# A change to a kernel

A Trainium2 kernel in raw Bass. Each change is traced through the code before it is run; then its result is given, and at the end why.

## The inputs

From the reference program:

~~~python
D_MODEL = 1024
BATCH = 1
SEQ = 256
DEPTH = 2
CTX_LEN = 256
GRID_W = 64
N_MOD = 9
D_FF = 2816
FFN_RES = 0.5
POOL_WIDTH = 256
POOL_WINDOWS = (2, 4, 8, 16)
POOL_GROUP = POOL_WIDTH // 4
DN_HEADS = 4
DN_DK = 64
DN_DV = 64
DN_CONV = 5
DN_CHUNK = 64
DN_QK = DN_HEADS * DN_DK
DN_VW = DN_HEADS * DN_DV
DN_CONV_CH = 2 * DN_QK + DN_VW
ATT_HEADS = 8
ATT_KV = 2
ATT_GROUP = ATT_HEADS // ATT_KV
ATT_HD = 64
ATT_BLOCK = 128
ROPE_BASE = 10000.0
N_BRANCH = 3
MIX_WIDTH = POOL_WIDTH + DN_VW + ATT_HEADS * ATT_HD
IN_SPLITS = (POOL_WIDTH, DN_CONV_CH, DN_VW, 4 * DN_HEADS,
             ATT_HEADS * ATT_HD, ATT_KV * ATT_HD, ATT_KV * ATT_HD, N_BRANCH * D_MODEL)
IN_COLS = POOL_WIDTH + DN_CONV_CH + DN_VW + 4 * DN_HEADS + ATT_HEADS * ATT_HD + 2 * ATT_KV * ATT_HD + N_BRANCH * D_MODEL
kernel_name = "hybrid_pool_deltanet_gqa_prefix_dit"
F32 = jnp.float32
_drawn_inputs = setup_inputs
def setup_inputs(seed: int = 0) -> dict:
    key = jax.random.key(seed)
    ks = iter(jax.random.split(key, 40))
    D = D_MODEL
    nrm = lambda shape, scale: jax.random.normal(next(ks), shape, F32) * scale
    gain = lambda shape: 1.0 + nrm(shape, 0.02)
    a_log = jnp.log(jax.random.uniform(next(ks), (DEPTH, 2, DN_HEADS), F32, 1.0, 16.0))
    dt = jnp.exp(jax.random.uniform(next(ks), (DEPTH, 2, DN_HEADS), F32, np.log(1e-3), np.log(1e-1)))
    dt_bias = dt + jnp.log(-jnp.expm1(-dt))
    w_branch = jnp.concatenate([nrm((DEPTH, POOL_WIDTH, D), POOL_WIDTH ** -0.5),
                                nrm((DEPTH, DN_VW, D), DN_VW ** -0.5),
                                nrm((DEPTH, ATT_HEADS * ATT_HD, D), (ATT_HEADS * ATT_HD) ** -0.5)], axis=1)
    return {
        "x": nrm((BATCH, SEQ, D), 1.0),
        "c": nrm((BATCH, D), 1.0),
        "ctx": nrm((BATCH, CTX_LEN, D), 1.0),
        "c_ctx": nrm((D,), 1.0),
        "w_ada": nrm((DEPTH, D, N_MOD * D), 0.5 * D ** -0.5),
        "b_ada": nrm((DEPTH, N_MOD * D), 0.02),
        "norm_ffn1": gain((DEPTH, D)),
        "w_ffn1_in": nrm((DEPTH, D, 2 * D_FF), D ** -0.5),
        "w_ffn1_out": nrm((DEPTH, D_FF, D), D_FF ** -0.5),
        "norm_mix": gain((DEPTH, D)),
        "w_in": nrm((DEPTH, D, IN_COLS), D ** -0.5),
        "pool_w": nrm((DEPTH, 4, POOL_GROUP, POOL_GROUP), POOL_GROUP ** -0.5),
        "pool_scale": gain((DEPTH, POOL_WIDTH)),
        "dn_conv": nrm((DEPTH, DN_CONV, DN_CONV_CH), DN_CONV ** -0.5),
        "dn_a_log": a_log,
        "dn_dt_bias": dt_bias,
        "dn_norm": gain((DEPTH, DN_DV)),
        "q_norm": gain((DEPTH, ATT_HD)),
        "k_norm": gain((DEPTH, ATT_HD)),
        "w_branch": w_branch,
        "w_out": nrm((DEPTH, D, D), D ** -0.5),
        "norm_ffn2": gain((DEPTH, D)),
        "w_ffn2_in": nrm((DEPTH, D, 2 * D_FF), D ** -0.5),
        "w_ffn2_out": nrm((DEPTH, D_FF, D), D_FF ** -0.5),
        "norm_final": gain((D,)),
    }
def setup_inputs(seed=0):
    import zlib
    import numpy as np
    out = dict(_drawn_inputs(seed))
    spreads = {}
    factors = {'norm_ffn1': 8.0,
     'norm_mix': 8.0,
     'pool_scale': 8.0,
     'dn_norm': 8.0,
     'q_norm': 8.0,
     'k_norm': 8.0,
     'norm_ffn2': 8.0,
     'norm_final': 2.794}
    for name, (base, spread) in spreads.items():
        noise = np.random.default_rng([zlib.crc32(name.encode()), seed]).standard_normal(out[name].shape)
        drawn = base * np.exp(spread * noise) if base else spread * noise
        out[name] = __import__('jax').numpy.asarray(drawn.astype(out[name].dtype))
    for name, factor in factors.items():
        out[name] = (out[name] * factor).astype(out[name].dtype)
    return out
~~~

## The kernel

This version passes the check below. Parts that the changes do not touch are left out, as marked.

~~~python
from contextlib import ExitStack
import numpy as np
import concourse.bass as bass
from concourse import mybir
F32 = mybir.dt.float32
F32R = mybir.dt.float32r
ACT = mybir.ActivationFunctionType
ALU = mybir.AluOpType
AXX = mybir.AxisListType.X
P = 128
D = 1024
KD = D // P
LAT, CTX = 256, 256
TOK = LAT + CTX
TT = TOK // P
# ... lines 16 to 21 left out
HD = 64
# ... lines 23 to 45 left out
assert 2 * sum(ADA_ROUNDS) == ADA_REST
V_ADA, V_N1, V_NM, V_N2, V_PS, V_CONV, V_DN, V_QN, V_KN = 0, 72, 80, 88, 96, 98, 128, 129, 130
N_VEC = 131
# ... lines 49 to 56 stand in the diff
SUM_POINTS, NORM_POINTS, LAST_POINTS = 3, 9, 2
LAST_UNITS = (4, 6)
Y_ORDER = (0, 1, 4, 5, 6, 7, 2, 3)
Y_EARLY = 6
# ... lines 61 to 76 stand in the diff
    if p < 0 or p + 1 >= len(gate_plan(l)):
        return range(0)
# ... lines 79 to 83 left out
def delta_point(l, w, i):
    return head_point(l, NAT[l]) + w * DELTA_POINTS + i
# ... lines 86 to 97 left out
def build_program(nc, a):
    with ExitStack() as ctx:
# ... lines 100 to 103 left out
        class Signal:
            def __init__(self, name, *per_layer):
                self.sem = sem(name)
                self.before = [sum(per_layer[:i]) for i in range(len(per_layer))]
            def at(self, layer, n):
                return self.before[layer] + n
# ... lines 110 to 118 left out
        ada = sb("ada", [P, 2, KD * P])
# ... lines 120 to 192 left out
        amT = sb("amT", [P, 16, P], at=s)
# ... lines 194 to 196 left out
        em = sb("em", [P, 2, 4, P], at=s)
        eg = sb("eg", [P, 2, 4, P], at=s)
        wT = sb("wT", [P, 2, TT, P], at=s)
# ... lines 200 to 203 left out
        beta = sb("beta", [P, TT, 8], at=s)
# ... lines 205 to 226 left out
        quads = [slice(q * QUAD, (q + 1) * QUAD) for q in range(P // QUAD)]
        def packed(h, q):
            r = quads[q]
            out = []
            for e in range(2):
                c = q * QUAD + e * SUB
                to = sub_pack[r, :].rearrange("p (i z t e) -> p e z t i", z=2, t=8, e=2)[:, e, :, 4 * h:4 * h + 4, :]
                old = amT[r, 4 * h:4 * h + 4, c:c + SUB].rearrange("p (o t) n -> p o t n", o=1)
                out.append((to, old.to_broadcast([QUAD, 2, 4, SUB]), minus_rows(e, r)))
            return out
        def sub_halves(r0, rows, c0, cols, row_step=SUB, col_step=1):
            return bass.AP(xm, 2 * P + r0 * SUB + c0, [[8 * P, P], [(SUB + 1) * SUB // 2, 2], [row_step, rows], [col_step, cols]])
        def sub_terms(at, left):
            if left:
                return bass.AP(xm, at, [[8 * P, P], [SUB, SUB // 2], [0, SUB // 2], [1, SUB // 2]])
            return bass.AP(xm, at, [[8 * P, P], [0, SUB // 2], [1, SUB // 2], [SUB, SUB // 2]])
        def turned_back(q, h):
            r = quads[q]
# ... lines 245 to 247 left out
        def t_mat(d, q):
            return tm[:, 8 * (1 - d) + q, :]
# ... lines 250 to 266 stand in the diff
        s_const = sem("const_loaded")
        s_gain = sem("final_gain_loaded")
# ... lines 269 to 345 left out
        bact = Signal("beta_ready", 1, 1)
# ... lines 347 to 356 left out
        nvr = Signal("never_rounded", 1, 1)
        nev = Signal("g_rows_masked", 8, 8)
# ... lines 359 to 365 stand in the diff
        gendx = Signal("g_end_exp", 1, 1)
        zro = Signal("t_zeroed", 2, 2)
# ... lines 368 to 372 left out
        amr = Signal("a_halves_ready", 4, 4)
# ... lines 374 to 434 left out
        def root_cols(l, i):
            return sum(2 * norm_tok(l, j) // P for j in range(9 if i >= 9 else 0, i))
        def conv_tok(l, j):
            return LAT if l and QKV_TILES[j] < 2 else TOK
        def decays(l, n):
            return n + 1 if l == 0 else n // 4 * 2 + min(n % 4, 1) + 1
        def outputs(l, w, t):
            return 4 * w + t + 1 if l == 0 else 2 * w + t - 1
        def n_lat(l):
            return (TT, LAT // P)[l]
        def spread_bank(i):
            return (0, 1, 4, 5)[i % 4]
# ... lines 447 to 453 stand in the diff
            return ((1, 3, 3), (4, 5, 5))[l][which]
        @block.sync
        def _(sp):
# ... lines 457 to 476 left out
            def mix(l):
                b0, no = MIX_BASE[l], (TOK, LAT)[l]
                def store(g):
                    sp.wait_ge(gev.sem, gev.at(l, g + 1))
                    sp.dma_start(gate_sums[l, g, :, 0:no], ada[:, g % 2, 0:no]).then_inc(s_gst[g % 2], 16)
                def gates(i):
                    for j in range(2):
                        sp.wait_ge(s_gst[j], 16 * (N_GATE // 2 * l + (3 * i + 4 - j) // 2))
                    if i >= 4:
                        sp.wait_ge(mg.sem, mg.at(l, i - 3))
                    sp.dma_start(gate_in[:, i % 4, :, 0:no],
                                 gate_sums[l, 3 * i:3 * i + 3, :, 0:no].rearrange("g p n -> p g n")
                                 ).then_inc(s_gld[i % 4], 16)
# ... lines 490 to 523 left out
        def _(pool):
# ... lines 525 to 528 left out
            def link(ins):
                chain[0] += 1
                ins.then_inc(s_pool, 1)
                pool.wait_ge(s_pool, chain[0])
# ... lines 533 to 561 left out
            def load_c(f):
                if f:
                    pool.wait_ge(*tile_ready(2, KD - 1))
                pool.dma_start(c_wide[:, :, :], a["c_rows"].rearrange("(o s) n -> o s n", o=1)
                               .to_broadcast([P, 2, D])).then_inc(s_wide, 16)
            def load_ada(r, wait=True):
                for j in range(2):
                    if wait:
                        pool.wait_ge(s_adu, 4 * r + 2 * j - 2)
                    pool.dma_start(ada[:, j, :], a["w_ada_t"][ADA_FIRST - KD + 2 * r + j]).then_inc(s_ada[j], 16)
            def mixer_pool(l):
                for w in range(2):
# ... lines 574 to 579 left out
                    if w:
                        pool.wait_ge(op.sem, op.at(l, outputs(l, 0, 3)))
                    for i in range(4 if l == 0 else 2):
                        pool.wait_ge(ega.sem, ega.at(l, decays(l, 4 * w + i)))
# ... lines 584 to 592 left out
                        ins.then_inc(qdd.sem, 1)
                        pool.wait_ge(qdd.sem, qdd.at(l, decays(l, 4 * w + i)))
# ... lines 595 to 604 left out
                    for t in range(3):
# ... lines 606 to 610 left out
                        pool.wait_ge(qdd.sem, qdd.at(l, decays(l, 4 * w + 3)))
# ... lines 612 to 642 left out
        def _(act):
            chain = [0]
            def link(ins):
                chain[0] += 1
                ins.then_inc(s_act, 1)
                act.wait_ge(s_act, chain[0])
# ... lines 649 to 666 left out
            def norm(s, l, which, n):
# ... lines 668 to 678 left out
                act.activation(rms[:, 0:n // P], ps[:, 6, 0:n // P], ACT.Sqrt, bias=eps_col[:, 0:1],
                               scale=1.0 / D).then_inc(s_rt, 1)
                if s == 0:
                    act.wait_ge(s_adad, 1)
                    act.activation(ada_rows[0:2, :, :], ps[0:2, 2:4, :], ACT.Copy).then_inc(s_adr, 1)
# ... lines 684 to 686 left out
                for k in range(KD):
                    act.wait_ge(s_t, KD * part(s) + k + 1)
                    if which == 3:
                        act.activation(out_t[:, k, :], buf_a[:, k % 2, 0:n], ACT.Identity,
                                       scale=nfin[:, k:k + 1]).then_inc(s_fin, 1)
# ... lines 692 to 694 left out
                    for i, cols in halves(n):
                        last = act.activation(buf_b[:, k % 2, cols], buf_a[:, k % 2, cols], ACT.Identity,
                                              bias=mod[:, l, 3 * which * KD + k, i:i + 1],
                                              scale=gain[:, l, which, k, i:i + 1])
                    link(last)
                    act.activation(h_hi[:, k, 0:n], buf_b[:, k % 2, 0:n], ACT.Copy).then_inc(s_hhi, 1)
                    if k == KD - 3 and s in FFN_STAGE:
                        casts(2, 4)
            def split_norm(s, l, which):
# ... lines 704 to 711 left out
                def root(p):
                    t = part_tiles(s, p, TOK)
                    act.wait_ge(s_sum, part(s, p) + 1)
                    act.activation(rms[:, t], ps[:, 6 + p, t], ACT.Sqrt, bias=eps_col[:, 0:1],
                                   scale=1.0 / D).then_inc(s_rt, 1)
                def shift(p, k):
# ... lines 718 to 721 left out
                    act.activation(norm_slot(k)[:, c], norm_slot(k)[:, c], ACT.Identity,
                                   bias=mod[:, l, 3 * which * KD + k, 1 - p:2 - p],
                                   scale=gain[:, l, which, k, 1 - p:2 - p]).then_inc(s_act, 1)
                def upper(p, k):
                    c = part_cols(s, p, TOK)
                    act.wait_ge(s_act, shifted[k])
                    act.activation(h_hi[:, k, c], norm_slot(k)[:, c], ACT.Copy).then_inc(s_hhi, 1)
# ... lines 729 to 751 left out
            def ffn(f):
                n = n_tok(f)
                b0, p0 = FFN_BASE[f], f * KF
                def finish(q, j):
# ... lines 756 to 758 left out
                    def upper():
                        act.wait_ge(s_mul, p0 + q + 1)
                        act.activation(a_hi[:, q, 0:n], buf_b[:, j, 0:n], ACT.Copy).then_inc(s_ahi, 1)
# ... lines 762 to 792 left out
            def mixer_act(l):
                b0, no = MIX_BASE[l], (TOK, LAT)[l]
                act.wait_ge(s_mixw, 16 * (l + 1))
                act.activation(ba_hi[:, :], ba_raw[:, :], ACT.Copy).then_inc(bah.sem, 1)
# ... lines 797 to 817 left out
                def take_tokens(n):
# ... lines 819 to 821 left out
                    act.activation(dst, ps[:, n - 5, 0:tok].rearrange("p (t n) -> p t n", n=P),
                                   ACT.Copy).then_inc(tke.sem, 1)
# ... lines 824 to 836 left out
                def roots(lo, hi):
# ... lines 838 to 843 left out
                    act.activation(rms[:, plain:end], ps[:, bank, plain:end], ACT.Sqrt, bias=eps_col[:, 0:1],
                                   scale=1.0 / HD).then_inc(hrt.sem, 1)
                def gate_sum(g):
                    act.wait_ge(s_pe, b0 + GATE_BLOCK + g + 1)
                    if l or g >= 2:
                        act.wait_ge(s_gst[g % 2], 16 * (N_GATE // 2 * l + g // 2))
                    act.activation(ada[:, g % 2, 0:no], ps[:, 6 + g % 2, 0:no], ACT.Copy).then_inc(gev.sem, 1)
                def gates(p):
                    for g in gates_finished(l, p):
                        gate_sum(g)
                        block(GATE_BLOCK + g + 3)
                def y_upper(j):
                    k = Y_ORDER[j]
                    act.activation(a_hi[:, KD + k, 0:no], y[:, k, 0:no], ACT.Copy).then_inc(yhi.sem, 1)
                for n in range(N_PROJ + 3):
# ... lines 859 to 862 left out
                    if n == 5:
                        act.wait_ge(bap.sem, bap.at(l, 1))
                        act.activation(ba_rowsT[0:16, :], ps[0:16, 6, :], ACT.Copy).then_inc(bat.sem, 1)
# ... lines 866 to 887 left out
                act.activation(beta[:, :, :], ba[:, :, 0:8], ACT.Sigmoid).then_inc(bact.sem, 1)
                act.wait_ge(s_bar, 16 * (l + 1))
                act.activation(neg_a[:, :], ba_rows[:, 8:16], ACT.Exp).then_inc(naa.sem, 1)
# ... lines 891 to 893 left out
                act.activation(ident_r, ident, ACT.Copy).then_inc(nvr.sem, 1)
# ... lines 895 to 900 left out
                for s in range(no // LAT):
                    act.wait_ge(pl1.sem, pl1.at(l, s + 1))
                    act.activation(pooled[:, s, :, :], ps[:, 4, :].rearrange("p (t n) -> p t n", t=2),
                                   ACT.Copy).then_inc(pl2.sem, 1)
# ... lines 905 to 912 left out
                for n in range(N + 1):
# ... lines 914 to 919 left out
                    if n >= 1:
# ... lines 921 to 924 left out
                        act.activation(probT[:, (n - 1) % 2, keys], ps[:, 2 + (n - 1) % 2, keys],
                                       ACT.Copy).then_inc(pte.sem, 1)
# ... lines 927 to 930 left out
                for j in range(4):
                    act.wait_ge(ntp.sem, ntp.at(l, j + 1))
                    dst = (k_nat, vd_nat)[j // 2]
                    act.activation(dst[:, :, (j % 2) * P:(j % 2 + 1) * P],
                                   ps[:, j % 2, :].rearrange("p (t n) -> p t n", t=TT), ACT.Copy).then_inc(nte.sem, 1)
                act.wait_ge(gct.sem, gct.at(l, 1))
                act.activation(g_exp[:, :, :, :], g_cum[:, :, :, :], ACT.Exp).then_inc(gex.sem, 1)
                act.wait_ge(gend.sem, gend.at(l, 1))
                act.activation(g_end[:, :, :, :], g_end[:, :, :, :], ACT.Exp)
                act.activation(g_state[:, :, :, :], g_state[:, :, :, :], ACT.Exp).then_inc(gendx.sem, 1)
                def decay_up(n):
                    i = n % 4
                    act.wait_ge(row.sem, row.at(l, n + 1))
                    if l == 0 or i < 2:
                        act.activation(decay_rows(i), ps[:, 2 + i % 2, :].rearrange("p (q n) -> p q n", q=4),
                                       ACT.Exp).then_inc(ega.sem, 1)
                def decay_mask(n):
# ... lines 948 to 972 stand in the diff
                    gates(delta_point(l, w, 1))
                    decay_up(4 * w + 3)
                    decay_mask(4 * w + 3)
                    ahead = gates_finished(l, delta_point(l, w, 2))
                    for g in ahead:
                        gate_sum(g)
                    pack(w, 0)
                    pack(w, 1)
                    for g in ahead:
                        block(GATE_BLOCK + g + 3)
                    gates(delta_point(l, w, 3))
                    late = gates_finished(l, delta_point(l, w, PREP_POINTS))
# ... lines 985 to 989 left out
                    for n in range(SPREAD, 2 * len(quads)):
                        to, back, half = turned_back(n // 2, n % 2)
                        last = act.activation(to, back, ACT.Copy, scale=half)
# ... lines 993 to 995 left out
                    for i in range(NL):
                        for h in range(2):
# ... lines 998 to 1000 left out
                            act.activation(um[:, 4 * h:4 * h + 4, :].rearrange("p q (i z c) -> p (q i) z c", z=2, c=b),
                                           solved_turned(b, h), ACT.Copy).then_inc(upd.sem, 1)
                        for g in late[-1:] if i == 0 else ():
                            block(GATE_BLOCK + g + 3)
                    for h in range(2):
                        for d in range(2):
                            act.wait_ge(fin.sem, fin.at(l, 4 * w + 2 * h + d + 1))
                            act.activation(u_mat(d)[:, 4 * h:4 * h + 4, :], t_bank(d, h), ACT.Copy).then_inc(uev.sem, 1)
                    for d in range(2):
                        act.wait_ge(wps.sem, wps.at(l, 2 * w + d + 1))
                        act.activation(wT[:, d, :, :], ps[:, 2 + d, :].rearrange("p (t n) -> p t n", t=TT),
                                       ACT.Copy).then_inc(wte.sem, 1)
                    for m in range(SCAN_POINTS):
# ... lines 1014 to 1019 stand in the diff
                gates(delta_point(l, 2, 0))
                roots(9, 11)
                gates(delta_point(l, 2, 1))
# ... lines 1023 to 1030 left out
                for i in range(KD):
# ... lines 1032 to 1035 left out
                    act.activation(a_hi[:, i, 0:no], buf_b[:, 0, 0:no], ACT.Copy).then_inc(mhi.sem, 1)
# ... lines 1037 to 1052 left out
        def _(vec):
            chain = [0]
            def link(ins):
                chain[0] += 1
                ins.then_inc(s_vec, 1)
                vec.wait_ge(s_vec, chain[0])
            def modulations(l, g0, g1):
                vec.wait_ge(s_const, 48)
                t0, t1 = g0 * KD, g1 * KD
# ... lines 1062 to 1086 left out
                vec.engine_nop().then_inc(s_mods, 1)
# ... lines 1088 to 1115 left out
            def split_norm(s):
# ... lines 1117 to 1122 left out
                def add(p, k):
# ... lines 1124 to 1149 left out
                def rest(p, k):
# ... lines 1151 to 1284 left out
            def mixer_vec(l):
# ... lines 1286 to 1291 left out
                def convolve(j):
# ... lines 1293 to 1297 left out
                    for i in range(TAPS):
# ... lines 1299 to 1305 left out
                        else:
                            vec.scalar_tensor_tensor(dst, src, w, dst, ALU.mult, ALU.add).then_inc(cnv.sem, 1)
                def gates(p):
                    for g in gates_finished(l, p - 1):
                        lower((g + 3) % RING, b0 + GATE_BLOCK + g + 3)
                for n in range(N_PROJ + 3):
                    if n >= RING:
                        lower(n % RING, b0 + n)
                    if n == 8:
# ... lines 1315 to 1319 left out
                        vec.tensor_tensor(gdt[:, :, :], ba[:, :, 8:16],
                                          ba_rows[:, 0:8].rearrange("p (o n) -> p o n", o=1)
                                          .to_broadcast([P, TT, 8]), ALU.add).then_inc(gab.sem, 1)
# ... lines 1323 to 1341 left out
                def rope(i):
# ... lines 1343 to 1349 left out
                    vec.tensor_tensor(dst, rms[:, 0:LAT], rms[:, LAT:TOK], ALU.add).then_inc(rop.sem, 1)
# ... lines 1351 to 1359 left out
                vec.wait_ge(bact.sem, bact.at(l, 1))
# ... lines 1361 to 1381 left out
                for n in range(N + 2):
# ... lines 1383 to 1395 left out
                        vec.tensor_copy(y[rows, 4 + t, cols], ps[rows, 4 + m % 2, 0:P]).then_inc(ate.sem, 1)
                    if n < N:
# ... lines 1398 to 1405 stand in the diff
                    sums = sub_sum.rearrange("p (i j) -> p i j", i=SUB)
                    t = sub_t.rearrange("p (i j) -> p i j", i=SUB)
                    link(vec.tensor_tensor(sums, raws[:, :, 0, :], raws[:, :, 1, :], ALU.add))
                    link(vec.tensor_scalar(sub_t, sub_sum, side_rows(1), None, ALU.mult))
                    link(vec.scalar_tensor_tensor(t, sub_sum.rearrange("p (i j) -> p j i", i=SUB), side_rows(0), t,
                                                  ALU.mult, ALU.add))
                    link(vec.tensor_tensor(sub_t, sub_t, low_mask, ALU.mult))
                    link(vec.tensor_copy(sub_t[:, 0:SUB * SUB:SUB + 1], ones[:, 0:SUB]))
                    gates(delta_point(l, w, PREP_POINTS - 1))
                    gates(delta_point(l, w, PREP_POINTS))
                    half = SUB // 2
                    for j in range(1, half - 1):
# ... lines 1418 to 1421 left out
                        link(vec.tensor_tensor(sub_halves(j + 1, rows, 0, j), sub_halves(j + 1, rows, 0, j), part, ALU.add))
# ... lines 1423 to 1426 left out
                    link(vec.tensor_reduce(made, terms, AXX, ALU.add))
# ... lines 1428 to 1434 left out
                    vec.engine_nop().then_inc(sbt.sem, 1)
                    vec.wait_ge(zro.sem, zro.at(l, w + 1))
                    for n in range(SPREAD):
# ... lines 1438 to 1441 left out
                vec.tensor_copy(g_cum[:, :, :, :], ps[:, 5, 0:2 * TT * 4].rearrange("p (d t h) -> p d t h", d=2, t=TT)
                                ).then_inc(gct.sem, 1)
                vec.wait_ge(gct.sem, gct.at(l, 1))
                totals = ps[:, 5, 32:64].rearrange("p (d t h) -> p d t h", d=2, t=TT)
                vec.tensor_scalar(g_minus[:, :, :, :], ps[:, 5, 0:2 * TT * 4].rearrange("p (d t h) -> p d t h", d=2, t=TT),
# ... lines 1447 to 1453 left out
                def scores_of(w, i):
                    d, h = i % 2, i // 2
                    cols = slice(2 * h * P, 2 * (h + 1) * P)
# ... lines 1457 to 1514 stand in the diff
                        for h in range(2):
# ... lines 1516 to 1518 left out
                        for h in range(2):
# ... lines 1520 to 1526 stand in the diff
                    for d in range(2):
                        vec.wait_ge(ups.sem, ups.at(l, 2 * w + d + 1))
# ... lines 1529 to 1535 stand in the diff
                        if t:
                            vec.wait_ge(ws.sem, ws.at(l, 3 * w + t))
                            for d in range(2):
                                tt = scan_tile(d, t)
                                for e in range(2):
                                    col = 4 * d + 2 * w + e
                                    last = vec.scalar_tensor_tensor(
                                        vnew[:, d, e, :], ps[:, 4 * e, d * HD:(d + 1) * HD],
                                        beta_minus[:, tt, col:col + 1], ub[:, 8 * d + 2 * tt + e, :],
                                        ALU.mult, ALU.add)
# ... lines 1546 to 1560 left out
                        if l == 0 or t >= 2:
                            vec.wait_ge(op.sem, op.at(l, outputs(l, w, t)))
# ... lines 1563 to 1571 left out
                            if t % 2 == 0:
                                vec.wait_ge(oe.sem, oe.at(l, outputs(l, w, t)))
# ... lines 1574 to 1592 left out
                for i in range(KD):
# ... lines 1594 to 1598 left out
                    vec.tensor_tensor(buf_b[:, 0, 0:no], rms[:, 0:no], g[:, 2], ALU.add).then_inc(mg.sem, 1)
# ... lines 1600 to 1633 left out
        def _(pe):
# ... lines 1635 to 1797 left out
            def mixer_pe(l):
# ... lines 1799 to 1833 left out
                def gates(p):
                    plan = gate_plan(l)
                    for c in range(plan[p], plan[p + 1]):
                        g, k = divmod(c, KD)
                        b = b0 + GATE_BLOCK + g
                        if k == 0:
                            pe.wait_ge(s_lo, b + 1)
                            if g >= 2:
                                pe.wait_ge(gev.sem, gev.at(l, g - 1))
                            else:
                                pe.wait_ge(bae.sem, bae.at(l, 1))
                        ins = products(ps[:, 6 + g % 2, 0:no], h_hi, h_lo, g, k, k, no, k == 0, k == KD - 1)
                        if k == KD - 1:
                            ins.then_inc(s_pe, 1)
# ... lines 1848 to 1941 left out
                for j in range(4):
# ... lines 1943 to 1945 left out
                    for t in range(TT):
# ... lines 1947 to 1949 left out
                for d in range(2):
                    ins = pe.matmul(ps[:, 5, d * TT * 4:(d + 1) * TT * 4], tri(d), gdt[:, :, 4 * d:4 * d + 4],
                                    start=True, stop=True)
                for d in range(2):
                    ins = pe.matmul(ps[:, 5, 32 + d * TT * 4:32 + (d + 1) * TT * 4], ones[:, :], gdt[:, :, 4 * d:4 * d + 4],
                                    start=True, stop=True)
                ins.then_inc(gcp.sem, 1)
# ... lines 1957 to 1963 stand in the diff
                        for q in range(4):
                            col = 4 * d + 2 * w + q % 2
                            ins = pe.matmul(ps[:, 2 + i % 2, q * P:(q + 1) * P],
# ... lines 1967 to 1981 stand in the diff
                        for q in range(4):
                            r = slice((q % 2) * HD, (q % 2 + 1) * HD)
                            cols = slice((t + q // 2) * P, (t + q // 2 + 1) * P)
                            ins = pe.matmul(ps[:, 4 + q % 2, cols], qkvT[r, 2 + w, cols], qkvT[r, 2 + w, cols],
                                            start=True, stop=True)
                            if l == 0 or t == 0:
# ... lines 1988 to 2002 stand in the diff
                    pe.wait_ge(low.sem, low.at(l, w + 1))
                    pe.wait_ge(lowa.sem, lowa.at(l, w + 1))
                    for i, b in enumerate(LEVELS):
# ... lines 2006 to 2011 stand in the diff
                            ins.then_inc(trp.sem, 1)
                            for q in range(4):
                                ins = pe.matmul(x_bank(h)[:, :, q, :].rearrange("p z (i c) -> p z i c", c=b),
                                                amT[:, 4 * h + q, :], t_old(b, 4 * h + q, 1), start=True, stop=True)
# ... lines 2016 to 2030 left out
                    for d in range(2):
# ... lines 2032 to 2038 stand in the diff
                    for d in range(2):
                        for q in range(8):
                            r = slice((q % 2) * HD, (q % 2 + 1) * HD)
                            ins = pe.matmul(ps[r, 2 + d, (q // 2) * P:(q // 2 + 1) * P], ke[:, 8 * d + q, :],
                                            u_mat(d)[:, q, :], start=True, stop=True)
                        ins.then_inc(wps.sem, 1)
                    pe.wait_ge(ube.sem, ube.at(l, 2 * w + 2))
                    pe.wait_ge(qdd.sem, qdd.at(l, decays(l, 4 * w + 3)))
                    def new_values(t, d, e):
                        return vnew[:, d, e, :] if t else ub[:, 8 * d + 2 * scan_tile(d, 0) + e, :]
                    for t in range(4):
                        if t:
                            pe.wait_ge(wte.sem, wte.at(l, 2 * w + 2))
                            pe.wait_ge(st.sem, st.at(l, 3 * w + t))
                            for d in range(2):
                                for e in range(2):
                                    r = slice(e * HD, (e + 1) * HD)
                                    ins = pe.matmul(ps[:, 4 * e, d * HD:(d + 1) * HD], wT[r, d, scan_tile(d, t), :],
# ... lines 2057 to 2062 stand in the diff
                            for d in range(2):
                                for e in range(2):
# ... lines 2065 to 2068 left out
                        if l == 0 or t >= 2:
                            if outputs(l, w, t) > 1:
                                pe.wait_ge(oe.sem, oe.at(l, outputs(l, w, t) - 1))
                            for d in range(2):
                                tt = scan_tile(d, t)
                                for e in range(2):
# ... lines 2075 to 2078 left out
                                                  start=True, stop=False)
                                    ins = pe.matmul(out, new_values(t, d, e), qkm[:, 8 * d + 2 * tt + e, :],
# ... lines 2081 to 2086 stand in the diff
                def branch(i, k0, k1):
                    bank = 3 * (i % 2) + (0 if k0 < 2 else 1 if k0 < 4 else 2)
# ... lines 2089 to 2091 left out
                gates(delta_point(l, 2, 0))
                for i in range(9, 11):
                    head_sum(i, no, 1)
                gates(delta_point(l, 2, 1))
# ... lines 2096 to 2211 left out
    proj, bas, gate, merge, outs, vec, pw, rows = [], [], [], [], [], [], [], []
# ... lines 2213 to 2251 left out
~~~

## The check

Each version is built for the chip and then run in the instruction-level simulator with its race detector on. The run must end, and the outputs must be finite and agree with the reference within bounds. A version can fail by a data race, a semaphore race, a deadlock, NaN or inf, wrong values, a read of memory that it has not written, or a refusal by the build. The simulator fills memory that was never written with NaN and refuses most reads of bytes that still belong to an earlier tile.

## Change 1, to the kernel above

~~~diff
--- before.py
+++ after.py
@@ -49,8 +49,8 @@
 LEVELS = (16, 32, 64)
 SUB = LEVELS[0]
 QUAD = 2 * SUB
-PREP_UNITS = ((6, 6), (5, 6))
-SPREAD, PACKED = 5, 2
+PREP_UNITS = ((6, 6), (5, 7))
+SPREAD, PACKED = 5, (2, 3)
 NAT = (4 * QH, 2 * QH)
 N_GATE = 3 * KD
 GATE_BLOCK, BRANCH_BLOCK = N_PROJ, N_PROJ + N_GATE
@@ -61,16 +61,16 @@
 POOL_POINTS = (4, 2)
 QKV_TILES = (2, 3, 4, 5, 0, 1)
 PREP_POINTS = 4
-SCAN_UNITS = ((1, 2, 0, 2, 0, 2, 0), (2, 3, 2, 3, 0, 3, 0))
-SCAN_POINTS = len(SCAN_UNITS[0])
+SCAN_UNITS = (((1, 1, 0, 1, 0, 1, 0), (1, 2, 0, 2, 0, 2, 0)), ((2, 2, 1, 1, 0, 1, 0), (2, 3, 2, 3, 0, 3, 0)))
+SCAN_POINTS = len(SCAN_UNITS[0][0])
 DELTA_POINTS = PREP_POINTS + 1 + SCAN_POINTS
 NORM_ORDER = (4, 5, 6, 7, 8, 0, 1, 2, 3)
 def gate_plan(l):
     units = [KD] * SUM_POINTS + [2] * NORM_POINTS + [2] * POOL_POINTS[l] + [(1, 2)[l]] * NAT[l]
-    rest = N_GATE * KD - sum(units) - sum(LAST_UNITS) - 2 * sum(SCAN_UNITS[l])
+    rest = N_GATE * KD - sum(units) - sum(LAST_UNITS) - sum(map(sum, SCAN_UNITS[l]))
     for w in range(2):
         n = rest * (w + 1) // 2 - rest * w // 2
-        units += [PREP_UNITS[l][w]] * PREP_POINTS + [n - PREP_UNITS[l][w] * PREP_POINTS] + list(SCAN_UNITS[l])
+        units += [PREP_UNITS[l][w]] * PREP_POINTS + [n - PREP_UNITS[l][w] * PREP_POINTS] + list(SCAN_UNITS[l][w])
     units += LAST_UNITS
     return [sum(units[:i]) for i in range(len(units) + 1)]
 def gates_finished(l, p):
@@ -250,17 +250,17 @@
         def t_old(b, q, n):
             return bass.AP(tm, q * P + b, [[16 * P, P], [8 * P - b, 2], [2 * b, n * 64 // b], [1, b]])
         def t_bank(d, h):
-            return ps[:, 3 - d + 2 * h, :].rearrange("p (q n) -> p q n", q=4)
+            return ps[:, 3 - d - 2 * h, :].rearrange("p (q n) -> p q n", q=4)
         def solved_turned(b, h):
-            return bass.AP(ps, (2 + 2 * h) * TOK, [[8 * TOK, P], [2 * b, 4 * 64 // b], [TOK + b, 2], [1, b]])
+            return bass.AP(ps, (2 - 2 * h) * TOK, [[8 * TOK, P], [2 * b, 4 * 64 // b], [TOK + b, 2], [1, b]])
         def x_bank(h):
-            return ps[:, h, :].rearrange("p (z q n) -> p z q n", z=2, q=4)
+            return ps[:, 4 + h, :].rearrange("p (z q n) -> p z q n", z=2, q=4)
         def x_half(h):
             return xm[:, 8 * h:8 * h + 8, :].rearrange("p (z q) n -> p z q n", z=2)
         def u_mat(d):
             return um[:, 8 * d:8 * d + 8, :]
-        eg_late = wT[:, :, :, :]
-        ub = em[:, :, :, :].rearrange("p a q (b n) -> p (a q b) n", b=2)
+        em_late = amT[:, 8:16, :].rearrange("p (a q) n -> p a q n", a=2)
+        ub = amT[:, 8:16, :].rearrange("p q (b n) -> p (q b) n", b=2)
         kd = eg[:, :, :, :].rearrange("p a q n -> p a (q n)")[:, :, 0:4 * HD].rearrange("p a (q n) -> p a q n", q=4)
         ps = ctx.enter_context(nc.psum_tensor("ps", [P, 8, 512], F32))
         mod_ps = ps[:, 7, 0:2 * DEPTH * ADA].rearrange("p (t s) -> p t s", s=2)
@@ -359,7 +359,8 @@
         gng = Signal("g_minus_ready", 1, 1)
         ega = Signal("eg_ready", 8, 4)
         eax = Signal("e_ready", 8, 8)
-        edn = Signal("e_used", 8, 8)
+        qkd = Signal("decayed_scores_ready", 2, 2)
+        ams = Signal("a_first_direction_ready", 4, 4)
         qdd = Signal("q_decayed", 8, 4)
         gram = Signal("grams_ready", 4, 4)
         gend = Signal("g_end_ready", 1, 1)
@@ -447,7 +448,11 @@
         def channel_rows(n):
             return (prob[:, 0, :], probT[:, 0, :], probT[:, 1, :])[n - 7]
         def decay_rows(i):
-            return (eg, eg_late)[i // 2][:, i % 2, :, :]
+            if i < 2:
+                return ada[:, i, TOK:2 * TOK].rearrange("p (q n) -> p q n", q=4)
+            return eg[:, i - 2, :, :]
+        def masked_decays(i):
+            return (em, em_late)[i // 2][:, i % 2, :, :]
         def scan_tile(d, t):
             return ((2, 3, 0, 1), (3, 2, 1, 0))[d][t]
         def mods_at(l, which):
@@ -948,25 +953,33 @@
                     w, i = divmod(n, 4)
                     d, t0 = i % 2, 2 * (i // 2)
                     act.wait_ge(nev.sem, nev.at(l, n + 1))
-                    if i >= 2:
-                        act.wait_ge(edn.sem, edn.at(l, n - 1))
+                    if w and i == 0:
+                        act.wait_ge(qkd.sem, qkd.at(l, 1))
                     for q in range(4):
                         col = 2 * w + q % 2
-                        last = act.activation(em[:, i % 2, q, :], ps[:, 2 + i % 2, q * P:(q + 1) * P], ACT.Exp,
+                        last = act.activation(masked_decays(i)[:, q, :], ps[:, 2 + i % 2, q * P:(q + 1) * P], ACT.Exp,
                                               bias=g_minus[:, d, t0 + q // 2, col:col + 1])
                     last.then_inc(eax.sem, 1)
+                    if d == 0:
+                        act.wait_ge(eax.sem, eax.at(l, n + 1))
+                        for q in range(4):
+                            col = 2 * w + q % 2
+                            last = act.activation(amT[:, 2 * i + q, :], masked_decays(i)[:, q, :], ACT.Copy,
+                                                  scale=beta[:, t0 + q // 2, col:col + 1])
+                        last.then_inc(ams.sem, 1)
                 def pack(w, h):
                     act.wait_ge(amr.sem, amr.at(l, 2 * w + h + 1))
-                    for q in range(PACKED, len(quads)):
+                    for q in range(PACKED[h], len(quads)):
                         for to, old, minus in packed(h, q):
                             last = act.activation(to, old, ACT.Copy, scale=minus)
                     last.then_inc(cmp.sem, 1)
                 act.wait_ge(gng.sem, gng.at(l, 1))
                 for w in range(2):
-                    decay_up(4 * w)
-                    decay_up(4 * w + 1)
-                    decay_mask(4 * w)
-                    decay_mask(4 * w + 1)
+                    if w == 0:
+                        decay_up(0)
+                        decay_up(1)
+                        decay_mask(0)
+                        decay_mask(1)
                     gates(delta_point(l, w, 0))
                     decay_up(4 * w + 2)
                     decay_mask(4 * w + 2)
@@ -1014,6 +1027,13 @@
                         gates(delta_point(l, w, PREP_POINTS + 1 + m))
                         if w and m < Y_EARLY:
                             y_upper(m)
+                        if w == 0 and m == 1:
+                            act.wait_ge(qdd.sem, qdd.at(l, decays(l, 1)))
+                            decay_up(4)
+                        if w == 0 and m == 3:
+                            decay_up(5)
+                        if w == 0 and m in (4, 5):
+                            decay_mask(m)
                 act.wait_ge(oe.sem, oe.at(l, outputs(l, 1, 3)))
                 for i in range(9, 11):
                     square(i, 9)
@@ -1398,8 +1418,6 @@
                         gates(head_point(l, n))
                 def sub_blocks(w):
                     pack(w, 1)
-                    if l == 0:
-                        scores_of(w, 3).then_inc(edn.sem, 1)
                     vec.wait_ge(cmp.sem, cmp.at(l, 2 * w + 2))
                     link(vec.transpose(sub_raw, sub_pack))
                     raws = sub_raw.rearrange("p (i h j) -> p i h j", i=SUB, h=2)
@@ -1457,58 +1475,46 @@
                     return vec.tensor_tensor(
                         qkm[:, 8 * d + 4 * h:8 * d + 4 * h + 4, :].rearrange("p (t e) n -> p t e n", e=2),
                         ps[:, 0:2, cols].rearrange("p e (t n) -> p t e n", t=2),
-                        em[:, i % 2, :, :].rearrange("p (t e) n -> p t e n", e=2), ALU.mult)
+                        masked_decays(i).rearrange("p (t e) n -> p t e n", e=2), ALU.mult)
                 def pack(w, h):
                     vec.wait_ge(amr.sem, amr.at(l, 2 * w + h + 1))
-                    for q in range(PACKED):
+                    for q in range(PACKED[h]):
                         for to, old, minus in packed(h, q):
                             last = vec.tensor_scalar(to, old, minus, None, ALU.mult)
                     link(last)
-                def decayed_grams(w, i):
-                    d, h = i % 2, i // 2
+                def decayed_grams(w, h):
                     t0 = 2 * h
                     a_half = amT[:, 4 * h:4 * h + 4, :].rearrange("p (t e) n -> p t e n", e=2)
-                    bt = beta[:, t0:t0 + 2, 4 * d + 2 * w:4 * d + 2 * w + 2]
-                    if d == 0:
-                        last = vec.tensor_tensor(
-                            a_half, em[:, d, :, :].rearrange("p (t e) n -> p t e n", e=2),
-                            bt.rearrange("p t (e o) -> p t e o", o=1).to_broadcast([P, 2, 2, P]), ALU.mult)
-                    else:
-                        vec.wait_ge(edn.sem, edn.at(l, 4 * w + i))
-                        for q in range(4):
-                            last = vec.scalar_tensor_tensor(amT[:, 4 * h + q, :], em[:, d, q, :],
-                                                            bt[:, q // 2, q % 2:q % 2 + 1], amT[:, 4 * h + q, :],
-                                                            ALU.mult, ALU.add)
-                        link(last)
-                        last = vec.tensor_tensor(a_half, a_half,
-                                                 ps[:, 4:6, t0 * P:(t0 + 2) * P].rearrange("p e (t n) -> p t e n", t=2),
-                                                 ALU.mult)
-                        last.then_inc(amr.sem, 1)
-                    if l == 0 and i == 3:
-                        return
-                    if l == 0 or i < 2:
-                        last = scores_of(w, i)
-                    elif d:
-                        last = vec.engine_nop()
-                    last.then_inc(edn.sem, 1)
+                    vec.wait_ge(ams.sem, ams.at(l, 2 * w + h + 1))
+                    vec.wait_ge(eax.sem, eax.at(l, 4 * w + 2 * h + 2))
+                    for q in range(4):
+                        col = 4 + 2 * w + q % 2
+                        last = vec.scalar_tensor_tensor(amT[:, 4 * h + q, :], masked_decays(2 * h + 1)[:, q, :],
+                                                        beta[:, t0 + q // 2, col:col + 1], amT[:, 4 * h + q, :],
+                                                        ALU.mult, ALU.add)
+                    link(last)
+                    vec.wait_ge(gram.sem, gram.at(l, 2 * w + 2))
+                    vec.tensor_tensor(a_half, a_half,
+                                      ps[:, 4:6, t0 * P:(t0 + 2) * P].rearrange("p e (t n) -> p t e n", t=2),
+                                      ALU.mult).then_inc(amr.sem, 1)
                 def y_lower(j):
                     k = Y_ORDER[j]
                     vec.wait_ge(yhi.sem, yhi.at(l, j + 1))
                     vec.tensor_tensor(a_lo[:, KD + k, 0:no], y[:, k, 0:no], a_hi[:, KD + k, 0:no].bitcast(F32),
                                       ALU.subtract).then_inc(ylo.sem, 1)
                 for w in range(2):
-                    if w:
-                        vec.wait_ge(op.sem, op.at(l, outputs(l, 0, 3)))
-                    for i in range(4):
-                        vec.wait_ge(eax.sem, eax.at(l, 4 * w + i + 1))
-                        vec.wait_ge(gram.sem, gram.at(l, 2 * w + i // 2 + 1))
-                        vec.wait_ge(bact.sem, bact.at(l, 1))
-                        decayed_grams(w, i)
-                        if i == 1:
-                            pack(w, 0)
-                        if i < PREP_POINTS - 1:
-                            gates(delta_point(l, w, i))
+                    vec.wait_ge(bact.sem, bact.at(l, 1))
+                    decayed_grams(w, 0)
+                    pack(w, 0)
+                    gates(delta_point(l, w, 0))
+                    gates(delta_point(l, w, 1))
+                    decayed_grams(w, 1)
+                    gates(delta_point(l, w, 2))
                     sub_blocks(w)
+                    vec.wait_ge(gram.sem, gram.at(l, 2 * w + 2))
+                    for i in range(4 if l == 0 else 2):
+                        last = scores_of(w, i)
+                    last.then_inc(qkd.sem, 1)
                     late = [GATE_BLOCK + g + 3 for g in gates_finished(l, delta_point(l, w, PREP_POINTS))]
                     assert len(late) <= 3
                     for i, b in enumerate(LEVELS):
@@ -1520,7 +1526,7 @@
                             n = 2 * NL * w + 2 * i + h
                             vec.wait_ge(yps.sem, yps.at(l, n + 1))
                             t = t_old(b, 4 * h, 4)
-                            v = ps[:, h, :].rearrange("p (z x c) -> p z x c", z=2, c=b)
+                            v = ps[:, 4 + h, :].rearrange("p (z x c) -> p z x c", z=2, c=b)
                             vec.tensor_tensor(t, t, v, ALU.subtract).then_inc(tup.sem, 1)
                         for n in late[i:i + 1]:
                             lower(n % RING, b0 + n)
@@ -1529,7 +1535,7 @@
                         bt = beta[:, :, 4 * d + 2 * w:4 * d + 2 * w + 2]
                         vec.tensor_tensor(
                             ub[:, 8 * d:8 * d + 8, :].rearrange("p (t e) n -> p t e n", e=2),
-                            ps[:, d, :].rearrange("p (t e n) -> p t e n", t=TT, e=2),
+                            ps[:, 4 + d, :].rearrange("p (t e n) -> p t e n", t=TT, e=2),
                             bt.rearrange("p t (e o) -> p t e o", o=1).to_broadcast([P, TT, 2, HD]),
                             ALU.mult).then_inc(ube.sem, 1)
                     for t in range(4):
@@ -1957,7 +1963,7 @@
                 pe.wait_ge(nte.sem, nte.at(l, 4))
                 pe.wait_ge(gct.sem, gct.at(l, 1))
                 for w in range(2):
-                    def decay_rows_of(i):
+                    def decay_rows_of(w, i):
                         n, d, t0 = 4 * w + i, i % 2, 2 * (i // 2)
                         if n >= 2:
                             pe.wait_ge(eax.sem, eax.at(l, n - 1))
@@ -1967,15 +1973,15 @@
                                             gdt[:, t0 + q // 2, col:col + 1].to_broadcast([P, P]), tri(d),
                                             start=q == 0, stop=True, skip_group_check=q > 0)
                         ins.then_inc(row.sem, 1)
-                    def never(i):
+                    def never(w, i):
                         n, d = 4 * w + i, i % 2
                         if l == 0 or i < 2:
                             pe.wait_ge(ega.sem, ega.at(l, decays(l, n)))
                         pe.matmul(ps[:, 2 + i % 2, :].rearrange("p (q n) -> p q n", q=4), ident_r, mask_never(d), start=False, stop=True,
                                   skip_group_check=True).then_inc(nev.sem, 1)
-                    decay_rows_of(0)
-                    decay_rows_of(1)
                     if w == 0:
+                        decay_rows_of(0, 0)
+                        decay_rows_of(0, 1)
                         pe.wait_ge(nvr.sem, nvr.at(l, 1))
                         pe.wait_ge(gend.sem, gend.at(l, 1))
                     for t in (0, 2):
@@ -1988,15 +1994,16 @@
                                 ins = pe.matmul(ps[:, q % 2, cols], qkvT[r, 2 + w, cols], qkvT[r, w, cols],
                                                 start=True, stop=True)
                         ins.then_inc(gram.sem, 1)
-                    never(0)
-                    never(1)
+                    if w == 0:
+                        never(0, 0)
+                        never(0, 1)
                     gates(delta_point(l, w, 0))
-                    decay_rows_of(2)
+                    decay_rows_of(w, 2)
                     gates(delta_point(l, w, 1))
-                    never(2)
-                    decay_rows_of(3)
+                    never(w, 2)
+                    decay_rows_of(w, 3)
                     gates(delta_point(l, w, 2))
-                    never(3)
+                    never(w, 3)
                     gates(delta_point(l, w, 3))
                     gates(delta_point(l, w, PREP_POINTS))
                     pe.wait_ge(eax.sem, eax.at(l, 4 * w + 4))
@@ -2006,6 +2013,8 @@
                         for h in range(2):
                             if i:
                                 pe.wait_ge(tup.sem, tup.at(l, 2 * NL * w + 2 * (i - 1) + h + 1))
+                            if i == 0 and h:
+                                pe.wait_ge(qkd.sem, qkd.at(l, w + 1))
                             for d in range(2):
                                 for q in range(4):
                                     ins = pe.transpose(t_bank(d, h)[:, q, :], t_mat(d, 4 * h + q), ident)
@@ -2032,7 +2041,7 @@
                         pe.wait_ge(uev.sem, uev.at(l, 4 * w + 3 + d))
                         for q in range(8):
                             h = 2 * w + q % 2
-                            ins = pe.matmul(ps[:, d, q * HD:(q + 1) * HD], u_mat(d)[:, q, :],
+                            ins = pe.matmul(ps[:, 4 + d, q * HD:(q + 1) * HD], u_mat(d)[:, q, :],
                                             vd_nat[:, q // 2, h * HD:(h + 1) * HD], start=True, stop=True)
                         ins.then_inc(ups.sem, 1)
                     pe.wait_ge(keg.sem, keg.at(l, w + 1))
@@ -2057,6 +2066,8 @@
                                                     state[r, t % 2, d, :], start=True, stop=True)
                             ins.then_inc(ws.sem, 1)
                             gates(delta_point(l, w, PREP_POINTS + 2 * t))
+                            if w == 0:
+                                (decay_rows_of, decay_rows_of, never)[t - 1](1, (0, 1, 1)[t - 1])
                             pe.wait_ge(vn.sem, vn.at(l, 3 * w + t))
                         if t < 3:
                             pe.wait_ge(kds.sem, kds.at(l, 3 * w + t + 1))
@@ -2081,6 +2092,8 @@
                                                     start=(t == 0), stop=True)
                             ins.then_inc(op.sem, 1)
                         gates(delta_point(l, w, PREP_POINTS + 1 + 2 * t))
+                        if w == 0 and t == 2:
+                            never(1, 0)
                     if w == 0:
                         pe.wait_ge(oe.sem, oe.at(l, outputs(l, 0, 3)))
                 bm = b0 + BRANCH_BLOCK
~~~

### Trace

**Step 1. Hunks in order.**
- Constants: `PREP_UNITS[1][1]` becomes 7 and `PACKED` becomes (2, 3).
- `SCAN_UNITS` is split per w, and `gate_plan` follows it.
- PSUM: `t_bank` h=1 moves from banks 5/4 to 1/0, with `solved_turned` following. `x_bank` moves from 0/1 to 4/5.
- SBUF: `eg_late` in `wT` disappears. `em_late` and `ub` both become `amT[:, 8:16]`.
- Signals: `edn` is removed; `qkd` (2 per layer) and `ams` (4 per layer) are added.
- `decay_rows`: i<2 moves to `ada[:, i, 512:1024]`, and i≥2 to `eg[:, i-2]`. `masked_decays` is new.
- ACT: `decay_mask` adds a scaled copy into `amT`. `pack` indexes `PACKED[h]`. Decays 4 and 5 move into the w=0 scan.
- DVE: `decayed_grams` runs per half, and scores follow `sub_blocks`. Reads of banks 0/1 move to 4/5. The `op` wait at w=1 is removed.
- PE: the decay helpers take w, rows and masks 4 and 5 (those of w=1 with i=0 and 1) run inside the w=0 scan, a `qkd` wait is added, and `ups` goes to `4 + d`.

**Step 2. Gate plan.** `QH` is not printed; the eight query heads suggest 8. Then layer 0 has 24+18+8+32 = 82 units first, scans of 4 and 7, and a rest of 192-82-10-11 = 89, split 44/45. Point 4 for w=0 covers chunks 106..125 and finishes two gates. For w=1 it covers 154..174, again two. Layer 1 has 78 first, scans of 7 and 13, and a rest of 84, split 42/42. Point 4 for w=0 covers 98..119 and finishes the gates ending at 103, 111 and 119. Three satisfy `assert len(late) <= 3`. DVE lowers `late[i:i+1]` for i=0..2, so all three are served. ACT lines 985 to 989 are left out, but the last block is visible at `late[-1:]`. With another `QH` the assertion cannot be evaluated here.

**Step 3. Can a gate starve behind the new DVE order?** DVE runs `gates(0)`, `gates(1)`, half 1, `gates(2)`. Half 1 needs `eax` 4w+4, hence `never(w, 3)`, hence PE past point 2. A gate g starting at chunk c needs its own block lowered, which DVE does for finished gate g-3, and that gate ended at c-17. With 7 units the last start in point 2 is u0+20, so g-3 ended by u0+3, in point 0. DVE `gates(1)` lowers exactly for `gates_finished(l, 0)`, before half 1. `gev` needs gate g-2, ended by c-9 = u0+11 in point 1, which ACT handles before `decay_up(4 * w + 3)`. No cycle.

**Step 4. Scan prefetch, semaphore by semaphore (w=0).** PE at t=1 runs gates(6) then rows n=4 (`row` 5). At t=2 it runs gates(8), rows n=5 (`row` 6), gates(9), `never(1, 0)` (`nev` 5). At t=3 it runs gates(10), then `never(1, 1)` (`nev` 6). ACT at m=1 runs gates(6), waits `qdd` 2, and `decay_up(4)` waits `row` 5. At m=3 `decay_up(5)` waits `row` 6; at m=4 `decay_mask(4)` waits `nev` 5; at m=5 mask 5 waits `nev` 6. Each ACT wait follows the ACT gates of the point that PE has just run. `never(1, 0)` waits `ega` at `decays(l, 4)`: 5 in layer 0, 3 in layer 1, supplied at m=1. `never(1, 1)` waits 6 or 4, supplied at m=3. Rows n=6 wait `eax` 5 and n=7 wait 6, both made at m=4 and 5. The order is acyclic, and values rise 1 to 8 with one producer engine each.

**Step 5. Do banks 2/3 clash with the scan?** `wps` fills them, ACT copies out, and PE waits `wte` 2w+2 at t=1 before rows n=4. The output and state matmul banks are left out. At t=0, however, those matmuls run without any printed `wte` wait, since that wait stands under `if t`. In the passing version, use of 2/3 at t=0 would collide with the `wT` copy. They are therefore elsewhere as far as the printed waits show. `ws` uses banks 0 and 4, gates 6 and 7.

**Step 6. Swapped solve banks.** Grams sit in 4/5, scores in 0/1. The first `x_bank(0)` write is bank 4, after `low`. Line 1434's region is left out, but DVE's gram reads signal `amr` and both packs wait for it, so the sub-block chain follows them. Transposes for h=0 use 3/2 after `eax` 4w+4. For h=1 they use 1/0 after `qkd` w+1, issued after the last score. `solved_turned` for h=1 starts at 0 and spans banks 0 and 1, matching. `ups` in 4/5 has the same relation to `x_bank` as before, and DVE reads `4 + d`. The scan waits `ube` 2w+2 and all `uev`, so 0, 1, 4 and 5 are drained. The y matmuls at 2016 to 2030 are left out.

**Step 7. Is `em` overwritten early?** Mask 4 writes `em[:, 0]` after `qkd` 1. DVE's grams and scores precede that increment, including reads of `em[:, 1]`, so mask 5 is covered too. Mask 4 also writes `amT[0:4]`. PE read that in the levels, and ACT has already waited for `fin`, a later PE instruction; the Trainium skill's TensorE page says matmuls complete in program order.

**Step 8. `amT[8:16]` carries two tenants.** Masks 2 and 3 write `em_late`. Half 1 and layer 0's scores read it on DVE; DVE writes `ub` only after its `ups` wait, and PE raises `ups` after its `qkd` w+1 wait, so the reads precede. For w=1, mask 6 overwrites `ub` after `nev` 7. PE issues that after its t=0 read of `ub` and its wait for `vn` 3, so DVE's `ub` reads are finished. Sizes match: 8·128 = 16·64 columns. The question of a third tenant remains: `sub_halves` and `sub_terms` place their scratch in `xm`; the other definitions are left out.

**Step 9. `ada` and `eg`.** `gate_sum` and the stores touch columns 0:no, at most 512, disjoint from 512:1024. `decay_up(4)` waits for Pool's second `qdd` of the layer, so both old `ada` halves have been read. Later `load_ada` DMAs are issued by Pool itself, after its own `qdd` waits. `eg` holds i=2,3, and `kd` aliases it. Pool waits for `qdd` at `decays(l, 4 * w + 3)` in its t loop. In w=1, `decay_up(6)` waits `row` 7, which PE produces after the w=0 matmuls reading `kd`. Pool's operand lines are left out, but `eg_late` no longer exists.

**Step 10. New ACT operands.** The copy reads `beta` as scale. ACT wrote `beta` much earlier. Is it ordered, since same-engine read-after-write needs a semaphore? DVE waits `bact` before producing `gct`, and ACT waits `gct`, which closes it. The copy's input is guarded by `act.wait_ge(eax.sem, eax.at(l, n + 1))`. `ams` runs 1..4 for n = 0, 2, 4, 6, and DVE waits 2w+h+1. Scalar columns 2w+e and 4+2w+e match directions 0 and 1, so the sum equals the old one.

**Step 11. Removed DVE waits.** The `op` wait protected `qkm` in w=1. Scores now wait `gram` 4, issued on PE after every w=0 output matmul, so the order holds. `edn` guarded the two `em` slots; four distinct places now exist. Layer 1 scores use i=0,1 only, as before. PE's `qkd` wait also puts `qkm` before its reads in the scan.

**Step 12. Packing split.** For h=1 DVE takes quads 0..2 and ACT quad 3; for h=0 it is 0..1 and 2..3. All are covered, and `last` is set in each.

**Step 13. Weighing.** No fault appears in the printed lines. The riskiest new access is `decay_mask(4)` writing `em` and `amT[0:4]` during the w=0 scan, closed by `act.wait_ge(qkd.sem, qkd.at(l, 1))` and the earlier `fin` waits. Remaining risk lies in unseen aliases of `ada` and `amT`, and in unseen scan banks, where a race would be likeliest. A pass is expected.

Verdict before the run: it passes the check (chance of passing: 80 in 100).

### Result

The version passed the check. It also gave the right result on a Trainium2 chip.

## Why change 1 passed

A near version failed with a data race:

~~~text
PsumBankConflict: PSUM bank conflict (core 0): DVE READ(ps) and the earlier PE WRITE(ps) both use PSUM bank 4, partitions 0-31, and nothing orders them: the earlier instruction is PE instruction #3244 and engine DVE is only synchronized with PE instructions through #3239.
Prior Instruction I-9690 :  PE Matmult out=[dt.float32@ps_set+2432:[[4096, 128], [1, 128]]] in=[dt.float32@qkvT_set+1920:[[3072, 64], [1, 128]], dt.float32@qkvT_set+1920:[[3072, 64], [1, 128]]] start_tensor_calc=True stop_tensor_calc=True tile_size=(64, 128) tile_position=(0, 0) 
[cut]
~~~

From that version to this one:

~~~diff
--- before.py
+++ after.py
@@ -50,5 +50,5 @@
 SUB = LEVELS[0]
 QUAD = 2 * SUB
-PREP_UNITS = ((6, 6), (5, 6))
+PREP_UNITS = ((6, 6), (5, 7))
 SPREAD, PACKED = 5, (2, 3)
 NAT = (4 * QH, 2 * QH)
@@ -1494,5 +1494,5 @@
                                                         ALU.mult, ALU.add)
                     link(last)
-                    vec.wait_ge(gram.sem, gram.at(l, 2 * w + h + 1))
+                    vec.wait_ge(gram.sem, gram.at(l, 2 * w + 2))
                     vec.tensor_tensor(a_half, a_half,
                                       ps[:, 4:6, t0 * P:(t0 + 2) * P].rearrange("p e (t n) -> p t e n", t=2),
~~~

The weak place is `decayed_grams(w, 0)` at w=1. PE writes the grams in two groups, t=0 and t=2. Both use banks 4 and 5, and each raises `gram` once. Half 0 reads only columns 0 to 255 of these banks, but collisions go by bank and quadrant, as the PSUM page states. DVE must therefore wait for both groups, and `vec.wait_ge(gram.sem, gram.at(l, 2 * w + 2))` does that.

The old kernel waited only for `2 * w + i // 2 + 1`. It was protected indirectly: `eax` needed `never(0)`, which PE issued after both groups. That still holds at w=0. At w=1, however, masks 4 and 5 now come from the w=0 scan, so `eax` 6 can be reached before the w=1 grams.

The near version waited for `2 * w + h + 1`, which is 3 at w=1, h=0. Its message names bank 4 and output offset 2432 = 4·512 + 384, hence t=2, q=2. Input offset 1920 = 3·512 + 384 gives `2 + w` = 3, so w=1. PE #3244 is five instructions past #3239. That fits layer 0's interleaved gram and score matmuls, with #3239 likely ending the first group. The DVE read is likely half 0's multiplication by `ps[:, 4:6, ...]`. The `PREP_UNITS` edit only shifts gate chunks and orders nothing here.

The trace in hindsight. The forecast was right, but no step closed the deciding risk. Steps 6 and 11 touch the gram reads and `gram` 4, yet never ask what orders half 0's read of banks 4 and 5 against the second gram group once masks 4 and 5 move ahead of the w=1 grams. Step 13 names `decay_mask(4)` as riskiest instead.

The unit counts of steps 2 and 3 and the semaphore values of step 4 recount correctly.

Step 2 rested on a guessed `QH`. Steps 5, 6 and 9 rested partly on left-out scan banks, y matmuls and Pool operands. The pass settles those doubts for the simulator's check; the separate chip run gave the right result.

To carry over. When producers are moved ahead into an earlier pass of a loop, list each consumer whose wait on them also implied that other PE writes were finished. Then check that its direct wait, or another wait that still implies it, covers every earlier write to the PSUM banks and quadrants it reads, even in columns it does not touch.
